# A change to a kernel

A Trainium2 kernel in raw Bass. Each change is traced through the code before it is run; then its result is given, and at the end why.

## The inputs

From the reference program:

~~~python
D_MODEL = 1024
BATCH = 1
SEQ = 256
DEPTH = 2
GRID_W = 64
CTX_LEN = 256
HEAD_DIM = 64
ATTN_SCALE = HEAD_DIM ** -0.5
CONV_A_CH = D_MODEL // 2
CONV_A_WIDTH = 31
CONV_B_CH = D_MODEL // 2
CONV_B_WIDTH = 3
CONV_SPLITS = [CONV_A_CH, 2 * CONV_A_CH, 2 * CONV_A_CH + CONV_B_CH, 2 * CONV_A_CH + 2 * CONV_B_CH]
CONV_IN_COLS = 2 * CONV_A_CH + 3 * CONV_B_CH
CONV_OUT_ROWS = CONV_A_CH + CONV_B_CH
GQA_Q_HEADS = (D_MODEL // 2) // HEAD_DIM
GQA_KV_HEADS = GQA_Q_HEADS // 4
NA_HEADS = (D_MODEL // 2) // HEAD_DIM
NA_WIN_ROWS = 8
NA_WIN_COLS = 16
Q_BLOCK = 128
ROPE_THETA = 10000.0
ROPE_AXIS_DIM = HEAD_DIM // 2
Q_COLS_C = GQA_Q_HEADS * HEAD_DIM
KV_COLS_C = GQA_KV_HEADS * HEAD_DIM
COLS_D = NA_HEADS * HEAD_DIM
ATTN_SPLITS = [Q_COLS_C, Q_COLS_C + KV_COLS_C, Q_COLS_C + 2 * KV_COLS_C,
               Q_COLS_C + 2 * KV_COLS_C + COLS_D, Q_COLS_C + 2 * KV_COLS_C + 2 * COLS_D]
ATTN_IN_COLS = Q_COLS_C + 2 * KV_COLS_C + 3 * COLS_D
N_GROUPS = 4
DEPTH_2 = 1
def setup_inputs(seed=0):
    out = dict(first_inputs(seed))
    for name, value in second_inputs(seed + 1).items():
        if name != "x":
            out[name + "_2"] = value
    return out
def setup_inputs(seed=0):
    import zlib
    import numpy as np
    out = dict(_drawn_inputs(seed))
    spreads = {}
    factors = {'ctx': 5.836,
     'ada_b': 4.859,
     'conv_a_dw_b': 8.0,
     'conv_a_ln_g': 8.0,
     'conv_a_ln_b': 8.0,
     'q_norm_g': 8.0,
     'k_norm_g': 8.0,
     'na_rel_bias': 8.0,
     'router_b1': 8.0,
     'router_b2': 8.0,
     'b_mod_2': 5.639,
     'norm1_g_2': 6.861,
     'ssm_a_re_2': 64.0,
     'ssm_a_im_2': 64.0,
     'ssm_log_dt_2': 64.0,
     'ssm_b_re_2': 64.0,
     'ssm_b_im_2': 64.0,
     'ssm_c_re_2': 64.0,
     'ssm_c_im_2': 64.0,
     'b_ssm_glu_2': 47.168,
     'kv_norm_g_2': 8.0,
     'idx_k_norm_g_2': 8.0,
     'norm2_g_2': 3.901}
    for name, (base, spread) in spreads.items():
        noise = np.random.default_rng([zlib.crc32(name.encode()), seed]).standard_normal(out[name].shape)
        drawn = base * np.exp(spread * noise) if base else spread * noise
        out[name] = jnp.asarray(drawn.astype(out[name].dtype))
    for name, factor in factors.items():
        out[name] = (out[name] * factor).astype(out[name].dtype)
    return out
~~~

## The kernel

This version passes the check below. Parts that the changes do not touch are left out, as marked.

~~~python
from contextlib import ExitStack
import numpy as np
import concourse.bass as bass
from concourse import mybir
ALU = mybir.AluOpType
ACT = mybir.ActivationFunctionType
F32 = mybir.dt.float32
F32R = mybir.dt.float32r
I32 = mybir.dt.int32
AX = mybir.AxisListType.X
P = 128
D = 1024
KD = D // P
SEQ = 256
TOK = 2 * SEQ
# ... lines 16 to 20 left out
CAP = 32
MOST = NE + 2 * TOK // CAP
RING = 6
SLOT = 4096
FFN = 2816
KF = FFN // P
PIECES = 36
EARLY = 4
EARLY_SUMMED = (4, 5, 6)
# ... lines 30 to 36 left out
TAPS = 31
# ... lines 38 to 48 left out
GELU_C = float(np.sqrt(2.0 / np.pi))
PARAM = dict(cond=16, cond2=8, ada_b0=48, ada_b1=48, b_mod=48, ln1_g=16, ln1_b=16, ln2_g=16, ln2_b=16,
# ... lines 51 to 53 left out
CONST = dict(ident=128, before=128, iota=SEQ, cos=64, sin=64, window=64, causal=512, rev=32, rev4=4, parity=2)
def places(widths):
    at, out = 0, {}
    for name, width in widths.items():
        out[name] = (at, width)
        at += width
    return out, at
PARAM_AT, PARAM_W = places(PARAM)
# ... lines 62 to 64 left out
        self.sem, self.n = sem, 0
# ... lines 66 to 68 left out
def weight_chunks(w):
    def rows(ap, c0, c1, k0=0, k1=None):
        v = ap.rearrange("(k p) n -> p k n", p=P)
        return v[:, k0:(k1 or v.shape[1]), c0:c1]
    def cols(ap, edges):
        return [rows(ap, a, b) for a, b in zip(edges, edges[1:])]
# ... lines 75 to 81 stand in the diff
    part = cols(w["attn_w_in"][0], [0, 512, 768, 1280, 1792, 2304])
    attn = iter([part[2]] + part[:2] + part[3:] + cols(w["attn_w_out"][0], [0, 512, 1024]))
    middle = [next(attn) if p is None else pieces[p] for p in MIDDLE]
    w_in = cols(w["w_in_2"][0], [0, 512, 1024, 1476, 1988, 2500, 3012, 3524])
    nothing = [None] * 2
    after = nothing + pieces[28:31] + w_in[:1] + nothing + w_in[1:5] + nothing + w_in[5:] + pieces[31:35]
    after += cols(w["w_ssm_glu_2"][0], [0, 1024, 2048])
    after += cols(w["w_attn_proj_2"][0], [0, 1024]) + pieces[35:] + cols(w["w_out_2"][0], [0, 512, 1024])
    edges = list(range(0, FFN, 512)) + [FFN]
    for a, b in zip(edges, edges[1:]):
        after += [rows(w["w_ffn_gate_2"][0], a, b), rows(w["w_ffn_up_2"][0], a, b)]
    after += [rows(w["w_ffn_down_2"][0], 0, D, k, min(k + 4, KF)) for k in range(0, KF, 4)]
    return before, middle, after
def two_blocks(nc, w, out):
    before, middle, after = weight_chunks(w)
    per_moe = 3 * NE
    start = {"before": 0, "moe0": len(before), "middle": len(before) + per_moe}
    start["moe1"] = start["middle"] + len(middle)
    start["after"] = start["moe1"] + per_moe
    with ExitStack() as ctx:
# ... lines 102 to 105 left out
        def rounded(name, of, first, width):
            return nc.alloc_sbuf_tensor_at(name, [P, width], F32R, offset=where[of] + 4 * first)
        where, widths = {}, {}
        sems = {}
        def sem(name):
            if name not in sems:
                sems[name] = ctx.enter_context(nc.semaphore(name))
            return sems[name]
# ... lines 114 to 124 left out
        mods = sb("mods", 96 + 96 + 48)
# ... lines 126 to 130 left out
        V_BANKS, A_BANKS = bank[:4], bank[4:]
        def v3(t, off, a, b):
            return t[:, off:off + a * b].rearrange("p (a b) -> p a b", a=a)
        def v4(t, off, a, b, c):
            return t[:, off:off + a * b * c].rearrange("p (a b c) -> p a b c", a=a, b=b)
        def pr(name, i=0, n=None):
            a, width = PARAM_AT[name]
            return par[:, a + i:a + (width if n is None else i + n)]
# ... lines 139 to 141 left out
        X = v3(x_t, 0, KD, TOK)
        H = v3(h_t, 0, KD, TOK)
# ... lines 144 to 146 left out
        MOD = [v3(mods, 0, 48, 2), v3(mods, 96, 48, 2), v3(mods, 192, 48, 1)]
        def mod(i, part, k, src):
            return MOD[i][:, part * 8 + k, src:src + 1]
        def chunk(n, k, cols):
            return v3(ring, (n % RING) * SLOT, k, cols)
        v_full, v_free, a_full, a_free = sem("v_full"), sem("v_free"), sem("a_full"), sem("a_free")
        slot_loaded = [sem(f"slot_loaded{i}") for i in range(RING)]
        marks = {}
        read_by = {}
        def conv_chunk(j):
# ... lines 157 to 163 stand in the diff
                return conv_chunk(5) + 2 + p - 12
            if p < 28:
                return start["middle"] + MIDDLE.index(p)
            return start["after"] + (2 + p - 28 if p < 31 else 16 + p - 31 + 3 * (p == 35))
        cond_pad, cond2_pad = v3(sm, 72, KD, 32), v3(par, PARAM_AT["c_im"][0], KD, 32)
        cond_kept = v3(par, PARAM_AT["rw"][0], KD, 32)
        def piece_rows(p):
            if p in (21, 22, 23):
                return b3[:, 5632 + P * (p - 21):5760 + P * (p - 21)]
            at = 5504 + P * (p // 2 if p < EARLY else p % 2) if p < 12 else (3584 + P * (p % 4) if p >= 28 else P * (p % 6))
            return b3[:, at:at + P]
        tok_in = v3(b12, 0, 4, D)
# ... lines 176 to 179 left out
        ya_pad, cb_pad = v4(b3, 0, 4, 2, PW), v4(b3, 4 * 2 * PW, 4, 2, QW)
# ... lines 181 to 184 left out
        acc = H
        h_tok = v3(b12, 0, 4, D)
# ... lines 187 to 198 left out
        slot_id, lane = b3[:, 5812:5813], sm[:, 26:27]
        n_chunks, key, later = [b3[:, 3616 + 40 * i:3649 + 40 * i] for i in range(3)]
        ahead, here, product, base_diag = [b3[:, 3744 + 32 * i:3776 + 32 * i] for i in range(4)]
# ... lines 202 to 251 left out
        def _(pe):
            lane = {"v": 0, "a": 0}
            def group(which, emit, b=None):
                n = lane[which]
                full, free, banks = (v_full, v_free, V_BANKS) if which == "v" else (a_full, a_free, A_BANKS)
                if n >= 4:
                    pe.wait_ge(free, n - 3)
                emit(banks[n % 4]).then_inc(full, 1)
                lane[which] = n + 1
            def taken():
                pe.wait_ge(v_free, lane["v"])
                if lane["a"]:
                    pe.wait_ge(a_free, lane["a"])
            left_out = [start["after"] + j for j, c in enumerate(after) if c is None]
            def loaded(n):
                loads = n // RING + 1 - sum(m < n and m % RING == n % RING for m in left_out)
                pe.wait_ge(slot_loaded[n % RING], 16 * loads)
            def done_with(n):
                read_by[n] = (lane["v"], lane["a"])
            def mark(name):
                marks[name] = (lane["v"], lane["a"])
            def sum_k(o, lhs, rhs, nk, parts=()):
                for k in range(nk):
                    for event, count in parts(k) if parts else ():
                        pe.wait_ge(sem(event), count)
                    last = pe.matmul(o, lhs(k), rhs(k), start=(k == 0), stop=(k == nk - 1))
                return last
            def channel_out(n, lanes, rhs, nk, ncols, ntok, parts=()):
                loaded(n)
                wt = chunk(n, nk, ncols)
# ... lines 282 to 286 left out
            def token_out(n, which, lhs, tiles, ncols, parts=()):
                loaded(n)
                wt = chunk(n, KD, ncols)
# ... lines 290 to 303 left out
            def to_four_banks(src, ntok):
                pe.wait_ge(v_free, lane["v"])
                spread_four(V_BANKS, src, ntok // 4, v_full)
                lane["v"] += 4
            def norm_sum(name, event, ones, parts):
                def emit(b):
                    for k, part in enumerate(parts):
                        pe.wait_ge(sem(f"{name}_{event}"), k + 1)
# ... lines 312 to 328 left out
            def transposes(b, pieces):
                for o, i in pieces:
                    last = pe.transpose(b[0:i.shape[-1], o:o + i.shape[0]], i, ident[0:i.shape[0], 0:i.shape[0]])
                return last
            def turn_state_weights(j):
                group("a", lambda b: transposes(b, [(P * i, s5w(4 * j + i)) for i in range(4)]))
            def moe(layer, tiles, pieces=((), (), ())):
                n0 = start[f"moe{layer}"]
                ntok = tiles * P
                half = ntok // 2
                def logits(b):
                    rw = par[:, PARAM_AT["rw"][0] + 288 * layer:]
                    for k in range(KD):
                        for event, count in made_by(2 * layer, k):
                            pe.wait_ge(sem(event), count)
# ... lines 344 to 353 left out
                pe.wait_ge(v_free, lane["v"])
                group("v", lambda b: transposes(b, [(P * c, logit_t[:, c * P:(c + 1) * P]) for c in range(tiles // 2)]))
                for i in range(2 * tiles):
                    t, half = i // 2, i % 2
# ... lines 358 to 377 left out
                            pe.matmul(v3(b, NE, tiles - 1, NE), cn("before"), sel[:, 1:tiles, :], start=False, stop=False)
# ... lines 379 to 422 left out
                pe.wait_ge(a_free, lane["a"])
                rows = value_rows.rearrange("p t n -> p (t n)")
# ... lines 425 to 428 left out
                def combine(n, half):
# ... lines 430 to 432 left out
                    pe.wait_ge(s["part_added"], n * KD + 4 * half + 8)
# ... lines 434 to 443 left out
                with pe.Fori(0, NE // 2) as pair:
                    for j in range(2):
                        e = pair * 2 + j
                        cs = [n0 + 3 * j + i for i in range(3)]
                        wg, wu, wd = chunk(cs[0], KD, HID), chunk(cs[1], KD, HID), chunk(cs[2], 4, D)
                        lower, upper = (bound[0], bound[1]) if j == 0 else (bound[1], bound[2])
                        with pe.Fori(lower, upper):
                            n = pe.snap(chunk_no)
                            pe.reg_add(chunk_no, chunk_no, 1)
                            def expert_loaded(i):
                                pe.wait_ge(slot_loaded[cs[i] % RING], pair * 16 + 16 * (cs[i] // RING + 1))
# ... lines 455 to 474 left out
                                pe.reg_load(bound[1], cum[0:1, bass.ds(e + 2, 1)])
                            expert_loaded(2)
                            pe.wait_ge(s["hid_ready"], n + 1)
                            pe.wait_ge(s["y_taken"], n + 1)
                            four_lanes(bank[2], hid_t.rearrange("p (k s) -> p k s", k=4), wd, 4, 256).then_inc(s["y_full"], 1)
# ... lines 480 to 491 stand in the diff
                loaded(n)
                wt = chunk(n, KD, 512)
                c = cond_pad if p < 21 else cond_kept if p < 24 else cond2_pad
                def emit(b):
                    for k in range(KD):
                        for j in range(4):
                            last = pe.matmul(b[32 * j:32 * j + 32, 0:P], c[:, k, :], wt[:, k, j * P:(j + 1) * P],
                                             start=(k == 0), stop=(k == KD - 1), tile_position=(0, 32 * j))
                    return last
                group("a", emit)
                done_with(n)
                mark(f"piece{p}")
            def turn_piece(p):
                pe.wait_ge(a_free, marks[f"piece{p}"][1])
                group("a", lambda b: transposes(b, [(0, piece_rows(p))]))
            def turn_pieces(ps):
                for p in ps:
                    pe.wait_ge(a_free, marks[f"piece{p}"][1])
                group("a", lambda b: transposes(b, [(P * i, piece_rows(p)) for i, p in enumerate(ps)]))
            def piece_step(p):
# ... lines 512 to 546 stand in the diff
                pe.wait_ge(sem("early_summed"), 2 * i + 2)
                def emit(b):
                    for j in range(4):
                        for src in range(2):
                            last = pe.matmul(b[:, 2 * j + src:2 * j + src + 1], wt[src][:, j * P:(j + 1) * P],
                                             ones_c[:, 0:1], start=True, stop=True)
                    return last
                group("v", emit)
                done_with(n)
            p = EARLY + len(EARLY_SUMMED)
            for j, which in enumerate("vaava"):
                n = conv_chunk(j)
                loaded(n)
                wt = chunk(n, KD, 512)
                for m in range(4):
                    if j:
# ... lines 563 to 569 stand in the diff
                    if j == 1 and m in (0, 2, 3):
                        early_sum((0, 2, 3).index(m))
                    if (j, m) in ((1, 3), (2, 1), (2, 3), (3, 1), (3, 3)):
                        piece_step(p)
                        p += 1
            turn_piece(11)
            mark("pieces")
            n = conv_chunk(5)
# ... lines 578 to 583 left out
            wt = chunk(n, KD, 512)
            pe.wait_ge(a_free, lane["a"])
            for m in range(4):
                for k in range(4, KD):
                    pe.matmul(A_BANKS[(lane["a"] + m) % 4][:, :], wt[:, k, m * P:(m + 1) * P], conv_y[:, k, :],
# ... lines 589 to 591 left out
            for m in range(4):
                def first_branch(b):
                    for k in range(4):
                        if m == 0:
                            pe.wait_ge(sem("conv_ya"), k + 1)
                        last = pe.matmul(b[:, :], wt[:, k, m * P:(m + 1) * P], conv_y[:, k, :], start=False, stop=(k == 3))
                    return last
                group("a", first_branch)
            done_with(n)
            channel_out(n + 1, "a", lambda k: conv_y[:, k, :], KD, 512, TOK)
            mark("y_conv")
# ... lines 603 to 670 left out
            for u in range(18):
# ... lines 672 to 675 left out
                if u == 2:
                    pe.wait_ge(a_free, lane["a"])
# ... lines 678 to 703 left out
            pe.wait_ge(a_free, lane["a"])
            mark("states_in")
            channel_out(n, "a", lambda k: U[:, k, :], KD, 512, SEQ, lambda k: [("u1_ready", k + 1)])
            pe.wait_ge(a_free, lane["a"])
# ... lines 708 to 760 left out
            def glu(j, m):
                if m == 0:
                    loaded(n + 20 + j)
                wt = chunk(n + 20 + j, 4, 1024)
# ... lines 765 to 780 left out
            def latent_score(u):
                h, t = u // 2, u % 2
                pe.wait_ge(v_free, marks[f"latent_query{h}"][0])
# ... lines 784 to 795 left out
            def latent_out(h):
                p0 = HD * (h % 2)
                pe.wait_ge(v_free, marks[f"mix{2 * h + 1}"][0])
# ... lines 799 to 828 left out
            pe.wait_ge(a_free, lane["a"])
# ... lines 830 to 835 left out
            for j in range(6):
                cols = min(512, FFN - 512 * j)
# ... lines 838 to 857 left out
            for c in range(4):
                wt = down_chunk(c)
# ... lines 860 to 878 left out
        def _(dv):
            step = Count(sem("dve_step"))
            taken = Count(v_free)
            def done():
                if step.n:
                    dv.wait_ge(step.sem, step.n)
                if taken.n:
                    dv.wait_ge(v_free, taken.n)
            def full():
                dv.wait_ge(v_full, taken.n + 1)
                return V_BANKS[taken.n % 4]
            def do(ins):
                step(ins)
                done()
# ... lines 893 to 905 left out
            def modulate(i, part, event, source=None, ks=range(KD)):
                for k in ks:
                    if source:
                        dv.wait_ge(sem(source), k + 1)
                    ins = dv.tensor_scalar(H[:, k, 0:SEQ], X[:, k, 0:SEQ], mod(i, part + 1, k, 0), mod(i, part, k, 0),
                                           ALU.mult, ALU.add)
                    ins.then_inc(sem(event), 1)
# ... lines 913 to 919 left out
            def modulate_scaled(norm, i, part, event, ks):
                for k in ks:
                    if k < KD - 1:
                        dv.wait_ge(sem(f"ln{norm}_scaled"), k + 2)
                    else:
                        dv.wait_ge(v_free, taken.n)
                    dv.tensor_scalar(H[:, k, 0:SEQ], X[:, k, 0:SEQ], mod(i, part + 1, k, 0), mod(i, part, k, 0),
                                     ALU.mult, ALU.add).then_inc(sem(event), 1)
# ... lines 928 to 932 left out
            def four_taken(ins):
                taken.n += 4
                return ins.then_inc(v_free, 4)
# ... lines 936 to 949 left out
            def moe(layer, tiles, prepare=None):
# ... lines 951 to 1006 left out
                if layer == 0:
# ... lines 1008 to 1037 left out
                    dv.sem_inc(v_free, 3)
# ... lines 1039 to 1059 left out
                own, both = picks[:, :, 0:tiles], v4(picked, 0, 2, tiles, CAP)
# ... lines 1061 to 1064 left out
                def place_tokens(n):
                    dv.wait_ge(s["picked"], n * 2 + 1)
                    tt(both, cn("iota", 0, CAP).unsqueeze(1).unsqueeze(1).broadcast_to([P, 2, tiles, CAP]),
                       own.unsqueeze(3).broadcast_to([P, 2, tiles, CAP]), ALU.is_equal).then_inc(s["picked"], 1)
# ... lines 1069 to 1080 left out
                def add_parts(n, half):
                    for j in range(4):
                        dv.wait_ge(s["part_full"], n * KD + 4 * half + j + 1)
                        a_ = acc[:, 2 * j + half, 0:ntok]
# ... lines 1085 to 1104 left out
            def residual(i, y, ntok, source, first):
                ready = Count(sem(f"ln{i}_ready"))
                for k in range(KD):
                    dv.wait_ge(source, first + k + 1)
                    ready(dv.scalar_tensor_tensor(X[:, k, 0:ntok], X[:, k, 0:ntok], ALPHA, y[:, k, 0:ntok],
                                                  ALU.mult, ALU.add))
            def block_norm(i, ntok):
                centre_and_scale(f"ln{i}", X[:, :, 0:ntok], KD, ntok)
            dv.memset(ones_d[:, :], 1.0 / D).then_inc(sem("ones"), 1)
            dv.memset(ones_m[:, :], 1.0 / 512).then_inc(sem("ones"), 1)
            dv.memset(ones_c[:, :], 1.0).then_inc(sem("ones"), 1)
            dv.memset(eps["ln"], LN_EPS).then_inc(sem("ones"), 1)
            dv.memset(eps["rms"], RMS_EPS).then_inc(sem("ones"), 1)
            step(dv.memset(cond_pad, 0.0))
# ... lines 1119 to 1141 stand in the diff
                dv.wait_ge(slot_loaded[n % RING], 16 * (n // RING + 1))
                second = second_sum[i]
                for k in range(KD):
                    for src, o in ((1, second), (0, wt[:, 0, :])):
                        c = cond_s[:, k, src:src + 1]
                        if k == 0:
                            step(dv.tensor_scalar(o, wt[:, 0, :], c, None, ALU.mult))
                            continue
                        dv.wait_ge(step.sem, step.n - 1 + (1 - src if k == KD - 1 else 0))
                        ins = dv.scalar_tensor_tensor(o, wt[:, k, :], c, o, ALU.mult, ALU.add)
# ... lines 1152 to 1155 left out
            def take_early(i):
                b = full()
                at = 4 * EARLY_SUMMED[i]
                taken(dv.tensor_copy(MOD[0][:, at:at + 4, :], v3(b, 0, 4, 2)))
# ... lines 1160 to 1162 left out
            do(dv.tensor_reduce(lane, b12[:, 4096:4224], AX, ALU.add))
            do(dv.tensor_scalar(sm[:, 27:28], lane, 1.0 / CAP, 0.5 - 0.5 / CAP, ALU.mult, ALU.subtract))
            do(dv.tensor_scalar(sm[:, 27:28], sm[:, 27:28], ROUND, ROUND, ALU.add, ALU.subtract))
            do(dv.scalar_tensor_tensor(lane, sm[:, 27:28], -float(CAP), lane, ALU.mult, ALU.add))
            step(dv.tensor_scalar(pick[:, :], lane.broadcast_to([P, P]), 0.0, None, ALU.is_equal))
# ... lines 1168 to 1171 left out
            do(dv.tensor_scalar(order[:, NE:NE + 1], lane, 2.0, 4096.0, ALU.is_lt, ALU.mult))
            do(tt(order[:, NE:NE + 1], order[:, NE:NE + 1], lane, ALU.subtract))
            step(dv.tensor_scalar(by_rank, lane, 2.0, None, ALU.is_ge))
            step(dv.scalar_tensor_tensor(first_two, lane, 2.0, lane, ALU.is_lt, ALU.mult))
            do(dv.tensor_scalar(order[:, NE:NE + 1], order[:, NE:NE + 1], float(NE), None, ALU.add))
# ... lines 1177 to 1192 left out
            for tap in range(TAPS):
                for m in range(4):
                    o = a_val[:, m, :].rearrange("p (s n) -> p s n", s=2)
                    src = ya_pad[:, m, :, tap:tap + SEQ]
                    wt = pr("dwa", m * TAPS + tap, 1)
# ... lines 1198 to 1202 left out
                    else:
                        dv.wait_ge(step.sem, step.n - 3 + m)
                        dv.scalar_tensor_tensor(o, src, wt, o, ALU.mult, ALU.add).then_inc(sem("cln_ready"), 1)
# ... lines 1206 to 1213 left out
            for tap in range(3):
                for m in range(4):
                    o = a_sig[:, m, :].rearrange("p (s n) -> p s n", s=2)
                    src = cb_pad[:, m, :, tap:tap + SEQ]
                    wt = pr("dwb", m * 3 + tap, 1)
# ... lines 1219 to 1227 left out
            dv.wait_ge(a_free, marks["pieces"][1])
# ... lines 1229 to 1232 left out
            dv.tensor_copy(st[:, 0:1], mods[:, 0:1]).then_inc(sem("mods_ready"), 1)
# ... lines 1234 to 1244 left out
            residual(1, H, TOK, sem("y_moe0"), 0)
# ... lines 1246 to 1293 left out
            at = 0
# ... lines 1295 to 1303 left out
            dv.tensor_scalar(st[:, 0:at], st[:, 0:at], 1.0 / HD, RMS_EPS, ALU.mult, ALU.add).then_inc(sem("head_stats"), 1)
# ... lines 1305 to 1352 left out
            dv.tensor_copy(cond2_pad[:, :, 2:3], cond2_s.unsqueeze(2)).then_inc(sem("s5_expanded"), 1)
# ... lines 1354 to 1360 left out
            def stat(i, u):
                at = 64 + 8 * i + 2 * (u % 4)
# ... lines 1363 to 1430 left out
            for m in range(4):
                first = marks["states_in"][1]
                dv.wait_ge(a_full, first + m + 1)
                dv.tensor_copy(xs_t[:, m, :], A_BANKS[(first + m) % 4][:, 0:SEQ]).then_inc(a_free, 1)
            dv.wait_ge(a_free, first + 4)
            scan, gelu = Count(sem("scan_done")), Count(sem("y_gelu"))
            def run_states(i):
                z = turned[i % 2]
                cos_t, sin_t = phases[i]
                both = lambda a: a.unsqueeze(2).broadcast_to([P, 4, 2, SEQ])
# ... lines 1441 to 1476 left out
            def dsa_variances():
                sq = pr("b_im", 0, 384)
                at = [0, 128, 192, 320]
# ... lines 1480 to 1593 left out
            first = marks["y_block2"][1] - 8
            for k in range(KD):
                dv.wait_ge(a_full, first + k + 1)
# ... lines 1597 to 1603 left out
            for k in range(KD):
# ... lines 1605 to 1608 left out
                dv.tensor_scalar(U[:, k, :], X2[:, k, :], pr("final", k, 1), None, ALU.mult).then_inc(sem("x_gained"), 1)
# ... lines 1610 to 1617 left out
        def _(ac):
            taken = Count(a_free)
            def full():
                ac.wait_ge(a_full, taken.n + 1)
                return A_BANKS[taken.n % 4]
            def act(o, i, f, **kw):
                return ac.activation(o, i, f, **kw)
            def modulate(i, part, event, source=None, ks=range(KD)):
                for k in ks:
                    if source:
                        ac.wait_ge(sem(source), k + 1)
                    ins = act(H[:, k, SEQ:TOK], X[:, k, SEQ:TOK], ACT.Identity, scale=mod(i, part + 1, k, 1),
                              bias=mod(i, part, k, 1))
                    ins.then_inc(sem(event), 1)
            def square(name, z, nk, sq, source):
                for k in range(nk):
                    if source == f"{name}_centred" and k == nk - 1:
                        ac.wait_ge(v_free, marks[f"{name}_mean"][0])
# ... lines 1636 to 1646 left out
            def scaled(name, k, nk):
                if k < nk - 1:
                    ac.wait_ge(sem(f"{name}_scaled"), k + 2)
                else:
                    ac.wait_ge(v_free, marks[f"{name}_inverse"][0])
# ... lines 1652 to 1657 left out
            def modulate_scaled(norm, i, part, event):
                for k in range(KD):
                    scaled(f"ln{norm}", k, KD)
                    for src in range(2):
                        if src or k < 2:
                            cols = slice(src * SEQ, (src + 1) * SEQ)
                            ins = act(H[:, k, cols], X[:, k, cols], ACT.Identity, scale=mod(i, part + 1, k, src),
                                      bias=mod(i, part, k, src))
                    ins.then_inc(sem(event), 1)
            def shift(name, i_shift, event):
                for k in range(KD):
                    scaled(name, k, KD)
                    act(U[:, k, :], U[:, k, :], ACT.Identity, bias=mod(2, i_shift, k, 0)).then_inc(sem(event), 1)
            def given_to_vector(n):
                taken.n += n
            def gated(i, part, ntok, o):
                for m in range(KD):
                    b = full()
                    for src in range(ntok // SEQ):
                        ins = act(o[:, m, src * SEQ:(src + 1) * SEQ], b[:, src * SEQ:(src + 1) * SEQ], ACT.Copy,
                                  scale=mod(i, part, m, src))
                    taken(ins)
            def moe(layer, tiles, pieces=((), (), ())):
# ... lines 1681 to 1684 left out
                for i in range(2 * tiles):
                    b, t, half = full(), i // 2, i % 2
                    rows = h_tok[:, t, 512 * half:512 * half + 512].rearrange("p (m k q) -> p m q k", m=2, k=KD)
# ... lines 1688 to 1717 left out
                for t in range(tiles):
                    ins = act(value_rows[:, t, :], b[:, 0:P], ACT.Copy, scale=ones_m[:, t:t + 1])
                taken(ins)
                for i in range(4):
                    b = full()
                    taken(act(spread[:, i, 0:ntok], b[:, 0:ntok], ACT.Copy))
                act(y_sb, cn("iota"), ACT.Copy, scale=0.0).then_inc(s["y_taken"], 1)
                ac.wait_ge(sem(f"table_ready{layer}"), 1 if layer else 2)
                total = ac.value_load(cum[0:1, NE:NE + 1], min_val=1, max_val=MOST)
                with ac.Fori(0, total) as n:
# ... lines 1728 to 1730 left out
                    act(y_sb, bank[2][:, 0:256], ACT.Copy).then_inc(s["y_taken"], 1)
                fetch_root()
                if layer == 0:
                    ac.wait_ge(sem("moe_done0"), 1)
                    for k in range(KD):
                        for src in range(2):
                            cols = slice(src * SEQ, (src + 1) * SEQ)
                            ins = act(H[:, k, cols], acc[:, k, cols], ACT.Copy, scale=mod(0, 5, k, src))
                        ins.then_inc(sem("y_moe0"), 1)
            first = PARAM_AT["ada_b1"][0]
            ac.dma_start(par[:, 0:first], w["params"][:, 0:first]).then_inc(sem("params"), 16)
# ... lines 1742 to 1744 left out
            act(sm[:, 0:16], pr("cond"), ACT.Silu).then_inc(sem("cond_ready"), 1)
            act(cond2_s, pr("cond2"), ACT.Silu).then_inc(sem("cond_ready"), 1)
            ac.wait_ge(sem("dve_step"), 2)
            ac.wait_ge(sem("cond_ready"), 2)
            act(cond_pad[:, :, 0:2], cond_s, ACT.Copy).then_inc(sem("cond_padded"), 1)
            act(cond_pad[:, :, 2:3], cond2_s.unsqueeze(2), ACT.Copy).then_inc(sem("cond_padded"), 1)
            def take_tokens(ks):
# ... lines 1752 to 1758 stand in the diff
                b = full()
                taken(act(MOD[i][:, at:at + 4, :], v3(b, 0, 4, 32)[:, :, c:c + width], ACT.Copy))
            def take_piece(p):
                b = full()
                taken(act(piece_rows(p), b[:, 0:P], ACT.Copy))
            def piece_step(p):
# ... lines 1765 to 1781 stand in the diff
            for j, (dst, f) in enumerate(((None, None), (a_sig, ACT.Sigmoid), (c_gate, ACT.Copy), (None, None),
                                          (b_gate, ACT.Copy))):
                for m in range(4):
                    if dst is not None:
                        b = full()
                        taken(act(dst[:, m, :], b[:, :], f))
# ... lines 1788 to 1790 left out
            take_turned(11)
            ac.wait_ge(sem("consts"), 32)
            fetch_root()
            take_mean(TOK)
            square("cln", a_val, 4, cln_sq, "cln_centred")
            root("cln_", TOK)
            for m in range(4):
                scaled("cln", m, 4)
                act(a_val[:, m, :], a_val[:, m, :], ACT.Silu, scale=pr("cln_g", m, 1), bias=pr("cln_b", m, 1)) \
                    .then_inc(sem("conv_ya"), 1)
            ac.wait_ge(sem("mods_ready"), 3)
            fetch_root()
            gated(0, 2, TOK, H)
            norm_stats(0, TOK)
            modulate_scaled(0, 0, 3, "h2_a0")
            moe(0, 4, ROUTER0)
            take_piece(18)
            take_piece(19)
            norm_stats(1, TOK, lambda: take_piece(20))
            modulate_scaled(1, 1, 0, "h_a1")
            act(dt, pr("log_dt"), ACT.Exp).then_inc(sem("dt_ready"), 1)
            for m in range(4):
                b = full()
                taken(act(qd_t[:, m, :], b[:, 0:SEQ], ACT.Copy))
            b = full()
            for i, p in enumerate(NORM1[:2]):
                ins = act(MOD[1][:, 4 * (p - 12):4 * (p - 12) + 4, :], v3(b, P * i, 4, 32)[:, :, 0:2], ACT.Copy)
            taken(ins)
            take_turned(NORM1[2])
            ac.wait_ge(sem("angle_ready"), 1)
            act(mag, ta, ACT.Exp).then_inc(sem("angle_done"), 1)
            act(sinv, turn, ACT.Sin, scale=TWO_PI).then_inc(sem("angle_done"), 1)
            act(cosv, cosv, ACT.Sin, scale=TWO_PI).then_inc(sem("angle_done"), 1)
            ac.wait_ge(sem("head_stats"), 1)
            act(st[:, 36:60], st[:, 0:24], ACT.Sqrt).then_inc(sem("head_stats"), 1)
            for m in range(4):
                b = full()
                taken(act(kd_t[:, m, :], b[:, :], ACT.Copy))
            for t in range(4):
                b = full()
                taken(act(vd_tok[:, t, :], b[:, :], ACT.Copy))
            def exponentials(u):
                for i in range(2):
# ... lines 1834 to 1839 left out
                    at = 2 * (u % 4) + i
                    act(prob[u % 3][i], bank[2 * (u % 2) + i][:, :], ACT.Exp, scale=SCALE, bias=st[:, 72 + at:73 + at],
                        accum_out=st[:, 80 + at:81 + at]).then_inc(sem("exp_done"), 1)
            exponentials(0)
            for u in range(17):
# ... lines 1845 to 1850 left out
                for i in range(2):
# ... lines 1852 to 1854 left out
                    act(prob_t[i].rearrange("p k n -> p (k n)"), bank[4 + i][:, :], ACT.Copy).then_inc(sem("pt_taken"), 1)
# ... lines 1856 to 1894 left out
            def phase(i):
                cos_t, sin_t = phases[i]
                ac.wait_ge(sem("phase_ready"), i + 1)
                act(sin_t, sin_t, ACT.Sin, scale=TWO_PI).then_inc(sem("phase_done"), 1)
                act(cos_t, cos_t, ACT.Sin, scale=TWO_PI).then_inc(sem("phase_done"), 1)
            def gelu_tanh(i):
                ac.wait_ge(sem("gelu_arg"), i + 1)
                act(gelu_t, gelu_t, ACT.Tanh, scale=GELU_C).then_inc(sem("gelu_tanh"), 1)
# ... lines 1903 to 1919 left out
            for t in range(2):
                b, cols = full(), slice(t * P, (t + 1) * P)
# ... lines 1922 to 1969 left out
            for m in range(KF):
                b = full()
                if m >= 4:
                    ac.wait_ge(v_free, marks["ffn"][0] + m - 3)
# ... lines 1974 to 1980 left out
            for t in range(2):
                act(fin[:, t, 512:1024], bank[3 + t][:, :], ACT.Copy, scale=st[:, 8 + t:9 + t]).then_inc(sem("fin_a"), 1)
        @block.gpsimd
        def _(po):
            step = Count(sem("pool_step"))
            def do(ins):
                step(ins)
                po.wait_ge(step.sem, step.n)
            def gain(i, j, ntok, name):
                for k in range(KD):
                    for event, count in made_by(i, k):
                        po.wait_ge(sem(event), count)
                    po.tensor_scalar(X[:, k, 0:ntok], X[:, k, 0:ntok], pr(f"{name}_g", 8 * j + k, 1),
                                     pr(f"{name}_b", 8 * j + k, 1), ALU.mult, ALU.add).then_inc(sem(f"x_normed{i}"), 1)
            for layer, tiles in ((0, 4), (1, 2)):
# ... lines 1996 to 2007 left out
                with po.Fori(0, total) as n:
# ... lines 2009 to 2013 left out
                    po.tensor_scalar(slot_id, slot_id, float(CAP), None, ALU.add).then_inc(weigh_step, 1)
# ... lines 2015 to 2019 left out
                if layer == 0:
# ... lines 2021 to 2023 left out
                    for h in range(HEADS):
                        po.wait_ge(sem("bias_in"), 16 * 2 * HEADS)
                        z = bias[h].rearrange("p (r c) -> p r c", r=6)
                        ins = po.tensor_tensor(z, z, cn("window").unsqueeze(1).broadcast_to([P, 6, 64]), ALU.add)
# ... lines 2028 to 2032 left out
            for i in range(4):
                cos_t, sin_t = phases[i]
                it = cn("iota").unsqueeze(1).broadcast_to([P, 4, SEQ])
                th = turn[:, 4 * i:4 * i + 4].unsqueeze(2).broadcast_to([P, 4, SEQ])
# ... lines 2037 to 2042 left out
            po.wait_ge(sem("gate_open"), 1)
            po.tensor_tensor(val, val, sig, ALU.mult).then_inc(sem("gated_ssm"), 1)
            po.wait_ge(sem("gated_ssm"), 1)
            po.tensor_tensor(sga, sga, val, ALU.mult).then_inc(sem("gated_ssm"), 1)
        @block.sync
# ... lines 2048 to 2058 stand in the diff
                for j, src in enumerate(chunks[first:], first):
                    n = start[name] + j
                    if n >= RING:
                        v, a = read_by[n - RING]
                        sp.wait_ge(v_full, v)
                        if a:
                            sp.wait_ge(a_full, a)
                    load(n, src)
            def load_bias():
                sp.wait_ge(v_full, marks["heads_turned"][0])
                sp.wait_ge(a_full, marks["heads_turned"][1])
                for h in range(HEADS):
                    for rr in range(2):
                        src = w["row_bias"][h, :, 1 - rr:7 - rr, :].rearrange("q r c -> q (r c)")
                        sp.dma_start(bias[h][64 * rr:64 * rr + 64, :], src).then_inc(sem("bias_in"), 16)
            def experts(layer):
# ... lines 2075 to 2078 left out
                for j in range(6):
                    v, a = read_by[n0 + j - RING]
                    sp.wait_ge(v_full, v)
                    if a:
                        sp.wait_ge(a_full, a)
                    load(n0 + j, ws[j % 3][j // 3])
                sp.wait_ge(sem(f"table_ready{layer}"), 1 if layer else 2)
                finished = [sem(f"{k}{layer}") for k in ("gate_full", "up_full", "y_full")]
                with sp.Fori(1, NE // 2) as pair:
                    for j in range(2):
                        done = sp.value_load(cum[0:1, bass.ds(pair * 2 + (j - 1), 1)], min_val=1, max_val=MOST)
                        expert = pair * 2 + j
                        if layer == 0:
                            expert = sp.value_load(expert_at[0:1, bass.ds(pair * 2 + j, 1)], min_val=0, max_val=NE - 1)
                        for i in range(3):
                            c = n0 + 3 * j + i
                            sp.wait_ge(finished[i], done)
                            src = ws[i][bass.ds(expert, 1)].rearrange("e p k n -> (e p) k n")
                            sp.dma_start(chunk(c, src.shape[1], src.shape[2]), src).then_inc(slot_loaded[c % RING], 16)
                total = [sp.value_load(cum[0:1, i:i + 1], min_val=1, max_val=MOST) for i in (NE - 1, NE)]
                return total, finished
            def after_experts(layer, name, chunks):
                total, finished = experts(layer)
                for j in range(RING):
                    if chunks[j] is None:
                        continue
                    sp.wait_ge(finished[j % 3], total[j // 3])
                    load(start[name] + j, chunks[j])
                straight_from(name, chunks, RING)
            def straight_from(name, chunks, first):
                for j in range(first, len(chunks)):
                    n = start[name] + j
                    if chunks[j] is None:
                        continue
                    if chunks[j - RING] is None:
                        sp.wait_ge(sem("scan_done"), 8)
                    else:
                        v, a = read_by[n - RING]
                        sp.wait_ge(v_full, v)
# ... lines 2118 to 2130 stand in the diff
            straight_from("middle", middle, 14)
            after_experts(1, "after", after)
            o = out[0].rearrange("(t p) d -> p t d", p=P)
            for t in range(2):
                sp.wait_ge(sem("fin_v"), t + 1)
                sp.wait_ge(sem("fin_a"), t + 1)
                sp.dma_start(o[:, t, :], fin[:, t, :]).then_inc(sem("stored"), 16)
            sp.wait_ge(sem("stored"), 32)
_WHOLE = ["x", "ctx", "ada_w", "w_mod_2", "conv_w_in", "conv_w_out", "attn_w_in", "attn_w_out",
          "expert_w_gate", "expert_w_up", "expert_w_down", "w_in_2", "w_ssm_glu_2", "w_attn_proj_2", "w_out_2",
          "w_ffn_gate_2", "w_ffn_up_2", "w_ffn_down_2"]
def packed_params(a):
    def cols(v):
        return v.reshape(-1, P).T
    def rows(v):
        return np.broadcast_to(v.reshape(1, -1), (P, v.size))
# ... lines 2147 to 2152 left out
    parts = dict(
        cond=np.stack([cols(a["c"]), cols(a["c_ctx"])], 2).reshape(P, 16), cond2=cols(a["c_2"]),
        ada_b0=cols(a["ada_b"][0]), ada_b1=cols(a["ada_b"][1]), b_mod=cols(a["b_mod_2"]),
        ln1_g=cols(a["ln1_g"]), ln1_b=cols(a["ln1_b"]), ln2_g=cols(a["ln2_g"]), ln2_b=cols(a["ln2_b"]),
        dw_b=cols(a["conv_a_dw_b"]), cln_g=cols(a["conv_a_ln_g"]), cln_b=cols(a["conv_a_ln_b"]),
        dwa=taps(a["conv_a_dw_w"]), dwb=taps(a["conv_b_dw_w"]),
        norm1=cols(a["norm1_g_2"]), norm2=cols(a["norm2_g_2"]), final=cols(a["final_g_2"]),
        ssm_d=cols(a["ssm_d_2"]), b_glu=cols(a["b_ssm_glu_2"]),
# ... lines 2161 to 2164 left out
        kv_g=rows(a["kv_norm_g_2"]), ki_g=rows(a["idx_k_norm_g_2"]), q_g=rows(a["q_norm_g"]), k_g=rows(a["k_norm_g"]),
# ... lines 2166 to 2171 left out
def packed_consts():
# ... lines 2173 to 2180 left out
    first = np.clip(qc - 8, 0, grid_w - 16)[:, None]
# ... lines 2182 to 2203 left out
~~~

## The check

Each version is built for the chip and then run in the instruction-level simulator with its race detector on. The run must end, and the outputs must be finite and agree with the reference within bounds. A version can fail by a data race, a semaphore race, a deadlock, NaN or inf, wrong values, a read of memory that it has not written, or a refusal by the build. The simulator fills memory that was never written with NaN and refuses most reads of bytes that still belong to an earlier tile.

## Change 1, to the kernel above

~~~diff
--- before.py
+++ after.py
@@ -75,7 +75,8 @@
     six = list(range(0, 6 * D + 1, 512))
     pieces = cols(w["ada_w"][0], six) + cols(w["ada_w"][1], six) + cols(w["w_mod_2"][0], six)
     conv = cols(w["conv_w_in"][0], range(0, 2561, 512))
-    before = [pieces[0], pieces[2], conv[0], pieces[1], pieces[3]] + pieces[EARLY:EARLY + 2]
+    quarters = [[rows(w["ada_w"][0], at + 256 * q, at + 256 * q + 256) for at in (0, D)] for q in range(EARLY)]
+    before = quarters[:2] + [conv[0]] + quarters[2:] + pieces[EARLY:EARLY + 2]
     for j, c in enumerate((1, 3, 4, 2), 1):
         before += [conv[c]] + (pieces[EARLY + 2 * j:EARLY + 2 * j + 2] if j < 4 else [])
     before += cols(w["conv_w_out"][0], [0, 512, 1024]) + pieces[12:18]
@@ -157,7 +158,7 @@
             return EARLY + 3 * j - (j == 5) * 2 if j else 2
         def piece_chunk(p):
             if p < EARLY:
-                return (0, 3, 1, 4)[p]
+                return (0, 1, 3, 4)[p]
             if p < 12:
                 return EARLY + 3 * ((p - EARLY) // 2) + 1 + (p - EARLY) % 2
             if p < 18:
@@ -480,12 +481,12 @@
                 combine(total, 0)
                 combine(total, 1)
             pe.wait_ge(sem("params"), 32)
-            pe.wait_ge(sem("x_in"), 64)
             pe.wait_ge(sem("ones"), 5)
-            def turn_tokens(ks):
-                for k in ks:
-                    group("va"[k % 2], lambda b: transposes(b, [(P * t, tok_in[:, t, k * P:(k + 1) * P]) for t in range(4)]))
-            turn_tokens(range(4))
+            def turn_tokens(q):
+                pe.wait_ge(sem(f"quarter{q}" if q else "x_in"), (32, 64, 64, 48)[q])
+                for k in (2 * q, 2 * q + 1):
+                    group("a", lambda b: transposes(b, [(P * t, tok_in[:, t, k * P:(k + 1) * P]) for t in range(4)]))
+            turn_tokens(0)
             pe.wait_ge(sem("cond_padded"), 2)
             def piece(p):
                 n = piece_chunk(p)
@@ -512,35 +513,36 @@
                 piece(p)
                 if p not in (EARLY + len(EARLY_SUMMED), LATENT[0]):
                     turn_piece(p - 1)
-            def early_pieces(a, b):
-                piece(a)
-                piece(b)
-                turn_piece(a)
-                turn_piece(b)
-            early_pieces(0, 2)
-            mark("mods_low")
-            pe.wait_ge(sem("x_high"), 64)
-            turn_tokens(range(4, KD))
-            n, first = conv_chunk(0), lane["v"]
-            pe.wait_ge(sem("conv_low"), 16)
-            wt = chunk(n, KD, 512)
-            for m in range(4):
-                pe.wait_ge(v_free, first + m - 3)
-                for k in range(4):
+            def early_piece(q):
+                pe.wait_ge(sem(f"quarter{q}"), (16, 64, 64, 48)[q])
+                piece(q)
+            def early_turn(q):
+                turn_piece(q)
+                mark(f"mods{q}")
+            def conv_quarter(b, q, m):
+                for k in (2 * q, 2 * q + 1):
                     if m == 0:
                         pe.wait_ge(sem("h_v0"), k + 1)
                         pe.wait_ge(sem("h_a0"), k + 1)
-                    pe.matmul(V_BANKS[(first + m) % 4][:, :], wt[:, k, m * P:(m + 1) * P], H[:, k, :],
-                              start=(k == 0), stop=False)
-            early_pieces(1, 3)
-            mark("mods")
-            def high_half(b, wt, m):
-                for k in range(4, KD):
-                    if m == 0:
-                        pe.wait_ge(sem("h_v0"), k + 1)
-                        pe.wait_ge(sem("h_a0"), k + 1)
-                    last = pe.matmul(b[:, :], wt[:, k, m * P:(m + 1) * P], H[:, k, :], start=False, stop=(k == KD - 1))
+                    last = pe.matmul(b[:, :], conv0[:, k, m * P:(m + 1) * P], H[:, k, :], start=(k == 0), stop=(k == KD - 1))
                 return last
+            early_piece(0)
+            early_turn(0)
+            turn_tokens(1)
+            conv0, first = chunk(conv_chunk(0), KD, 512), lane["v"]
+            for q in range(3):
+                if q == 0:
+                    pe.wait_ge(sem("conv_in"), 16)
+                for m in range(4):
+                    if q == 0 and first + m > 3:
+                        pe.wait_ge(v_free, first + m - 3)
+                    conv_quarter(V_BANKS[(first + m) % 4], q, m)
+                    if m == 1:
+                        early_piece(q + 1)
+                    if m == 2:
+                        early_turn(q + 1)
+                if q < 2:
+                    turn_tokens(q + 2)
             def early_sum(i):
                 n = piece_chunk(EARLY_SUMMED[i])
                 wt = [chunk(n, KD, 512)[:, 0, :], second_sum[i]]
@@ -563,7 +565,7 @@
                         group(which, lambda b: sum_k(b[:, :], lambda k: wt[:, k, m * P:(m + 1) * P],
                                                      lambda k: H[:, k, :], KD))
                     else:
-                        group(which, lambda b: high_half(b, wt, m))
+                        group(which, lambda b: conv_quarter(b, 3, m))
                     mark(f"conv{j}_{m}")
                     if m == 3:
                         done_with(n)
@@ -1119,23 +1121,17 @@
             step(dv.memset(b3[:, :], 0.0))
             dv.wait_ge(sem("params"), 32)
             done()
-            def take_tokens(ks):
-                for k in ks:
-                    b = full()
-                    taken(dv.tensor_copy(X[:, k, :], b[:, :]))
-            take_tokens((0, 2))
-            for half, event in enumerate(("mods_low", "mods")):
-                dv.wait_ge(a_free, marks[event][1])
+            for q in range(EARLY):
+                dv.wait_ge(a_free, marks[f"mods{q}"][1])
                 for part in range(2):
-                    at = 8 * part + 4 * half
-                    m = MOD[0][:, at:at + 4, :]
-                    do(dv.scalar_tensor_tensor(m, m, float(part), pr("ada_b0", at, 4).unsqueeze(2).broadcast_to([P, 4, 2]),
-                                               ALU.add, ALU.add))
+                    at = 8 * part + 2 * q
+                    m = MOD[0][:, at:at + 2, :]
+                    step(dv.scalar_tensor_tensor(m, m, float(part), pr("ada_b0", at, 2).unsqueeze(2).broadcast_to([P, 2, 2]),
+                                                 ALU.add, ALU.add))
+                done()
                 dv.tensor_copy(st[:, 0:1], mods[:, 0:1]).then_inc(sem("mods_ready"), 1)
-                dv.wait_ge(sem("mods_ready"), half + 1)
-                modulate(0, 0, "h_v0", ks=range(4 * half, 4 * half + 4))
-                if half == 0:
-                    take_tokens((4, 6))
+                dv.wait_ge(sem("mods_ready"), q + 1)
+                modulate(0, 0, "h_v0", ks=(2 * q, 2 * q + 1))
             def early_sum(i):
                 n = piece_chunk(EARLY_SUMMED[i])
                 wt = chunk(n, KD, 512)
@@ -1752,7 +1748,11 @@
                 for k in ks:
                     b = full()
                     taken(act(X[:, k, :], b[:, :], ACT.Copy))
-            take_tokens((1, 3))
+            take_tokens((0, 1))
+            def take_quarter(q):
+                b = full()
+                both = MOD[0][:, 0:16, :].rearrange("p (s k) c -> p s k c", s=2)[:, :, 2 * q:2 * q + 2, :]
+                taken(act(both, v4(b, 0, 2, 2, 32)[:, :, :, 0:2], ACT.Copy))
             def take_turned(p):
                 i, c, width = (p // 12, 0, 2) if p < 24 else (2, 2, 1)
                 at = 4 * (p % 12)
@@ -1765,17 +1765,13 @@
                 take_piece(p)
                 if p not in (EARLY + len(EARLY_SUMMED), LATENT[0]):
                     take_turned(p - 1)
-            for half in range(2):
-                for p in (half, half + 2):
-                    take_piece(p)
-                for p in (half, half + 2):
-                    take_turned(p)
-                ac.wait_ge(sem("mods_ready"), half + 1)
-                ac.wait_ge(v_free, 2 + 2 * half)
+            for q, ahead in enumerate(((2, 3), (4, 5), (6, 7), ())):
+                take_piece(q)
+                take_quarter(q)
+                ac.wait_ge(sem("mods_ready"), q + 1)
                 ac.wait_ge(a_free, taken.n)
-                modulate(0, 0, "h_a0", ks=range(4 * half, 4 * half + 4))
-                if half == 0:
-                    take_tokens((5, 7))
+                modulate(0, 0, "h_a0", ks=(2 * q, 2 * q + 1))
+                take_tokens(ahead)
             ac.dma_start(par[:, first:], w["params"][:, first:]).then_inc(sem("consts"), 16)
             ac.dma_start(con[:, P:], w["consts"][:, P:]).then_inc(sem("consts"), 16)
             p = EARLY + len(EARLY_SUMMED)
@@ -2048,11 +2044,11 @@
         def _(sp):
             x_rows = w["x"][0].rearrange("(t p) d -> p t d", p=P)
             c_rows = w["ctx"][0].rearrange("(t p) d -> p t d", p=P)
-            def load_tokens(cols, event):
-                for t in range(2):
-                    sp.dma_start(tok_in[:, t, cols], x_rows[:, t, cols]).then_inc(sem(event), 16)
-                    sp.dma_start(tok_in[:, 2 + t, cols], c_rows[:, t, cols]).then_inc(sem(event), 16)
-            load_tokens(slice(0, 512), "x_in")
+            def load_tokens(q):
+                cols = slice(256 * q, 256 * q + 256)
+                event = sem(f"quarter{q}" if q else "x_in")
+                sp.dma_start(tok_in[:, 0:2, cols], x_rows[:, :, cols]).then_inc(event, 16)
+                sp.dma_start(tok_in[:, 2:4, cols], c_rows[:, :, cols]).then_inc(event, 16)
             def load(n, src):
                 sp.dma_start(chunk(n, src.shape[1], src.shape[2]), src).then_inc(slot_loaded[n % RING], 16)
             def straight(name, chunks, first=0):
@@ -2118,13 +2114,15 @@
                         if a:
                             sp.wait_ge(a_full, a)
                     load(n, chunks[j])
-            load(0, before[0])
-            load(1, before[1])
-            load_tokens(slice(512, D), "x_high")
-            sp.dma_start(chunk(2, KD, 512)[:, 0:4, :], before[2][:, 0:4, :]).then_inc(sem("conv_low"), 16)
-            load(3, before[3])
-            load(4, before[4])
-            sp.dma_start(chunk(2, KD, 512)[:, 4:KD, :], before[2][:, 4:KD, :]).then_inc(slot_loaded[2], 16)
+            for q in range(EARLY):
+                load_tokens(q)
+                n = piece_chunk(q)
+                shift, scale = before[n]
+                sp.dma_start(chunk(n, KD, 512)[:, :, 0:256], shift).then_inc(sem(f"quarter{q}"), 16)
+                sp.dma_start(chunk(n, KD, 512)[:, :, 256:512], scale).then_inc(slot_loaded[n], 16)
+                ks = slice(2 * q, 2 * q + 2)
+                sp.dma_start(chunk(2, KD, 512)[:, ks, :], before[2][:, ks, :]) \
+                    .then_inc((sem("conv_in"), sem("quarter1"), sem("quarter2"), slot_loaded[2])[q], 16)
             straight("before", before, 5)
             after_experts(0, "middle", middle[:14])
             load_bias()
~~~

### Trace

1. Hunks in order.
- weight_chunks: `quarters` holds four pairs (shift, scale) of 256 columns of ada_w; `before` becomes [q0, q1, conv0, q2, q3] + pieces[4:6].
- piece_chunk: p<4 maps to (0,1,3,4).
- PE head: `turn_tokens(q)` waits x_in or quarter{q}, then two "a" groups.
- PE: `early_piece`, `early_turn`, `conv_quarter`, and a loop over q replace the half scheme; V banks are held open for the conv.
- PE conv0: the last quarter goes through group("v").
- DVE: four mods quarters, modulate of k 2q and 2q+1; token copies dropped.
- ACT: take_tokens((0,1)), `take_quarter`, new loop.
- SP: load_tokens(q), piece quarters and conv0 row quarters, semaphores x_in, quarter0..3, conv_in, slot_loaded.

2. SP increments per semaphore. load_tokens(0): x_in += 32. q=0: shift → quarter0 +16; scale → slot_loaded[0] +16; conv rows k 0,1 → conv_in +16. q=1: tokens → quarter1 +32; shift +16; conv rows +16 on quarter1: total 64; scale → slot_loaded[1]. q=2: quarter2 the same, 64; scale → slot_loaded[3]. q=3: tokens 32 + shift 16 = 48 on quarter3; scale → slot_loaded[4]; conv rows → slot_loaded[2] +16.
PE waits: turn_tokens uses (32,64,64,48)[q] with x_in for q=0: 32. early_piece uses (16,64,64,48). Each waits for the full total, so no intermediate value of a shared semaphore is relied on. The Trainium skill's DMA page warns that two DMAs in flight sharing a semaphore can fill each other's count; only a full total is safe, and these are full totals.

3. Does the loading of each slot satisfy `loaded(n)`? For n=0,1,3,4: n//6+1 = 1, wait 16 on slot_loaded. Slot 2: conv_quarter q=3 at j=0 follows `loaded(n)` with n=2: 16. Good: the last conv rows. Rows of q=1,2 are covered by quarter1, quarter2, waited in early_piece(1), (2), but conv q=1 must come after those: turn_tokens(1) precedes the loop and waits quarter1 = 64; q=1 conv is later. turn_tokens(2) runs at the end of q=0 trip and early_piece(2) within q=1; q=2 conv follows. conv q=0 waits conv_in 16. Ordered.

4. Is chunk 5 loading etc. disturbed? `straight("before", before, 5)` loads n=5 with no wait, then n=6 waits read_by[0], n=7 read_by[1], n=8 read_by[2], set by done_with. piece(p) calls done_with(n) with n=piece_chunk(p)=0,1,3,4. Chunk 2 done_with at j=0, m=3. Block order: the sync block is traced last, so read_by is filled. `len(before)`: 2+1+2+2=7, as before, so conv_chunk indices hold. before[2] is conv[0]; before[0],[1],[3],[4] are pairs unpacked as `shift, scale`, and n=piece_chunk(q) hits exactly them. `middle` uses `pieces[p]`, unaffected. Whether SP sees piece_chunk: it is defined in two_blocks. Good.

5. Weight layout. Shift: rows(ada_w[0], 256q, 256q+256) → columns 0..255 of the slot; scale: 1024+256q → 256..511. piece does four col tiles j of 128: j=0: shift k-block 2q, j=1: shift 2q+1, j=2: scale 2q, j=3: scale 2q+1. Output at partitions 32j, free 0:P. piece_rows(q) is 128 partitions by 128; transposing gives b[0:128, 32j + source]. take_quarter reads v4(b,0,2,2,32)[:, :, :, 0:2]: [s, kk, c], offset 64s+32kk+c. Matches j = 2s+kk. Destination MOD[0][:, 0:16, :] viewed (s k) with k=8: s=0 → indices 0..7 shift, s=1 → 8..15 scale; k in 2q..2q+1. modulate uses mod(i, part+1, k) as scale and mod(i, part, k) as shift with part 0: indices k and 8+k. Right. `v4` on a PSUM bank slices b[:, 0:128] and views it as for an SBUF tensor; v3(b,...) is used in kept code. The ACT operand has partition plus 3 dims, [2,2,2] on both sides; the ISA layout on the SBUF page is 4-D, so it is legal.

6. `rearrange("p (s k) c -> p s k c", s=2)` on an AP of MOD[0][:, 0:16, :]: strides s=16, k=2, c=1. Expressible.

7. PE "a" group order against ACT consumption. PE issue: T0,T1 (tokens k0,k1), piece0, turn0, T2,T3, then q=0 trip: after m=1 piece1, after m=2 turn1; after the trip T4,T5; q=1: piece2, turn2; T6,T7; q=2: piece3, turn3; then no more turns. ACT: take_tokens(0,1); q=0: take_piece0, take_quarter0, modulate, tokens 2,3; q=1: piece1, quarter1, modulate, tokens 4,5; and so on; last ahead is (). The sequences agree: indices 0,1 tokens, 2 piece0, 3 turn0, 4,5 tokens, 6 piece1, 7 turn1, 8,9, 10, 11, 12,13, 14, 15. Total 16 both sides.
Does turn_piece's emission match? `turn_piece(p)` waits a_free ≥ marks["piece{p}"][1], then one group. Piece0 mark: lane a = 3 after its group; a_free ≥ 3 means ACT copied piece0 rows. Good.

8. "v" lane: formerly token groups used "v" for even k (4 in all); now lane["v"]=0 at the conv, `first`=0. The guard `first + m > 3` is false for m 0..3; V_BANKS[0..3] untouched earlier, so no wait is needed. At j=0 the group("v") uses n=0..3 with n>=4 false, banks[n%4] = V_BANKS[m]: same as (first+m)%4. The accumulations start at q=0,k=0 with start=True in each bank; each bank has one group open. The DVE's `taken` starts at 0 for v_free, consistent: previously it took four token groups, now none. Marks v are trace counts, so they shift with it. Is any hard-coded v count left? The ACT `ac.wait_ge(v_free, 2+2*half)` was dropped. A head wait elsewhere in the DVE uses taken.n. A Python note: if marks of v are used as "m - 3" offsets, they are relative.

9. Who consumes the conv0 v groups? "vaava", DVE's own `full()`, at taken.n=0 → V_BANKS[0]. In between, early_sum uses group "v" at j==1; order as before. Bank parity: 4 fewer groups in v, and a had 4 token groups + 8 = 12, now 8+8=16. Shift by 4 in both, so banks mod 4 are unchanged for absolute bank references such as bank[2] or exponentials.

10. a-lane waits at the start: group a with n≥4 waits a_free ≥ n-3: index 4 waits 1, etc. Deadlock? Trace ACT: mods quarter0 → a_free 4; DVE waits a_free ≥ marks["mods0"][1] = 4, does the biases, increments mods_ready to 1, ACT waits mods_ready ≥ 1. mods_ready is incremented only by DVE copies: st copy after done, value q+1. Later "mods_ready" ≥ 3 in kept ACT code: `ac.wait_ge(sem("mods_ready"), 3)` before `gated(0, 2, TOK, H)`. Previously the head raised it to 2 and the pieces-time copy `dv.tensor_copy(st[:, 0:1], mods[:, 0:1]).then_inc(sem("mods_ready"), 1)` (after waiting marks["pieces"]) raised it to 3. Now the head raises it to 4, and the later copy to 5. So the ACT wait of 3 is met after quarter 2, and no longer waits for the later bias adds.

11. What does that lose? The later DVE code: `dv.wait_ge(a_free, marks["pieces"][1])`, then left-out lines 1229 to 1232 and the tensor_copy. Those lines presumably finish the rest of MOD[0] (adding ada_b0, and +1 to scale) for parts 2 onward: gated(0, 2, ...) reads mod(0, 2, m, src) = MOD[0] index 16+m. EARLY_SUMMED = 4,5,6 puts raw sums at 16..27 through take_early; only parts 0 and 1 get their bias in the head. So the bias for part 2 is added somewhere before the third increment.

12. Does another path order ACT's gated after that DVE work? gated reads full() on a_full: the "a" groups of conv_w_out on PE. PE waits conv_ya (produced by ACT), the conv_y second branch (DVE, in left-out lines and around taps 0..2), and a_free.ACT produces conv_ya itself. On DVE the order printed is the 31-tap loop, the 3-tap loop, then `dv.wait_ge(a_free, marks["pieces"][1])`, the hidden four lines, the copy. The conv_y branch k=4..7 is finished by the 3-tap section, before the bias work. conv_ya rests on cln statistics, whose scale DVE gives; where centre_and_scale("cln") sits is left out, but it would have to come after the copy to order anything. The only printed link from the bias adds to `gated` is mods_ready, and its threshold is stale: 3 is now reached when quarter 2 is done, long before.

13. Remaining places. DVE modulate q reads X of k=2q, 2q+1: q=1 waits marks["mods1"][1] = 8, covering token indices 4 and 5; q=3 waits 16. Bias adds use step and then done(), so the copy and modulate follow their completion; the two adds write disjoint columns. piece_rows(0) and (1) share 5504: take_piece(1) follows take_quarter(0), whose a_full came from the transpose reading piece 0, so that reuse is ordered. h_v0 and h_a0 reach 8 each; conv_quarter waits k+1 at m=0. In trip q=0, the PE wait for h at k=0 needs ACT's modulate 0, which precedes ACT's tokens 2,3; T2,T3 were already issued, and no cycle arises. q=1 needs modulate 1, fed by turn1, issued in trip 0 after m=2: no cycle.

14. Weighing. Loads, banks, layouts and group order close. The fault is the mods_ready count: four head increments instead of two, while `ac.wait_ge(sem("mods_ready"), 3)` stays. ACT's read of MOD[0] part 2 in `gated(0, 2, TOK, H)` then stands unordered with DVE's bias adds on the same bytes. The hidden lines 1229 to 1232 leave a small doubt. On a schedule where DVE happens to be early the values would still be right, so the forecast is a data race reported by the detector rather than wrong values.

Verdict before the run: it fails with a data race (chance of passing: 12 in 100).

### Result

The version failed with a data race.

~~~text
RaceCondition: Single-core race (core 0)
READ(mods_60) without proper synchronization with prior op WRITE(mods_60) which is DVE instruction #260, but this READ is only synchronized with DVE instructions through #259.
Prior Instruction I-5683 : DVE TensorTensor wait:S[a_free]>=38 out=[dt.float32@mods_60_set+32:[[240, 128], [1, 64]]] in=[dt.float32@mods_60_set+32:[[240, 128], [1, 64]], dt.float32@par_54_set+40:[[3488, 128], [1, 32], [0, 2]]] op=AluOpType.add  update:S[dve_step]++1
Current Instruction I-8084 : ACT Activation wait:S[a_full]>=41 out=[dt.float32@h_t_51_set:[[4096, 128], [1, 256]]] in=[dt.float32@bank_set+2048:[[4096, 128], [1, 256]], 0, dt.float32@mods_60_set+32:[[240, 128], [1, 1]], 0] func=ActivationFunctionType.Copy 
~~~

## Trying a fix

Steps 10 and 14 found it. DVE instruction #260, I-5683, adds ada_b0 to mods columns 32 to 95; I-8084 is `gated`. Its wait of 3 must again mean the later copy, so the head's first two counts move to another semaphore, which also preserves any left-out threshold.

~~~diff
--- before.py
+++ after.py
@@ -1130,6 +1130,7 @@
                                                  ALU.add, ALU.add))
                 done()
-                dv.tensor_copy(st[:, 0:1], mods[:, 0:1]).then_inc(sem("mods_ready"), 1)
-                dv.wait_ge(sem("mods_ready"), q + 1)
+                ready = sem("mods_first" if q < 2 else "mods_ready")
+                dv.tensor_copy(st[:, 0:1], mods[:, 0:1]).then_inc(ready, 1)
+                dv.wait_ge(ready, q % 2 + 1)
                 modulate(0, 0, "h_v0", ks=(2 * q, 2 * q + 1))
             def early_sum(i):
@@ -1769,5 +1770,5 @@
                 take_piece(q)
                 take_quarter(q)
-                ac.wait_ge(sem("mods_ready"), q + 1)
+                ac.wait_ge(sem("mods_first" if q < 2 else "mods_ready"), q % 2 + 1)
                 ac.wait_ge(a_free, taken.n)
                 modulate(0, 0, "h_a0", ks=(2 * q, 2 * q + 1))
~~~

Quarters 0 and 1 raise `mods_first` to 1 and 2; quarters 2 and 3 raise `mods_ready` to 1 and 2, and the copy after the later bias adds makes 3. The kept ACT wait then covers I-5683. DVE waits for each of its increments in the head, so their order holds. One more semaphore is used. The main risk is a second fault behind this one, since the run stopped before the expert loops. Chance of passing: 86 in 100.

The patched version passed the check.

The pass confirms that ACT's scale read now follows the bias adds; the patched version was not run on a chip. The patch cures the race and keeps all four quarters, at the cost of one more semaphore. That the later copy follows the bias adds was a guess at left-out lines, which the pass supports. "must again mean the later copy" is too strong: the wait needed only a count that this copy alone completes.

## Why change 1 failed

The deciding rule is in the Trainium skill's architecture page: engines run independently and synchronize only through semaphores. A wait names a count, not an instruction. Before the change the head loop made two increments, so the third, and with it ACT's wait of 3, belonged to the copy after the bias adds. A chip could gate with modulation values lacking their bias (not run).

The trace in hindsight. The forecast was right, and step 10 decided it. Steps 10 to 12 rested on left-out lines: that no unseen line increments `mods_ready`, that the bias adds of the later parts stand before the copy, and that cln work does not order them. The message settles the last point, since ACT is synchronized only through #259, and it shows that #260 adds from `ada_b0`. The pass of the patched version agrees with the other two. Step 12 asked too much in saying that the cln work would have to come after the copy to order anything: work after the bias adds would have been enough, and the message shows none that does so. The "+1 to scale" in step 11 was a guess at left-out lines; the named instruction is a plain add. The count of 38 agrees with the code: 16 head groups, 12 conv groups and 10 piece groups.

To carry over. When a change alters how many times a loop increments a semaphore, recount every later wait on that semaphore, including those in unchanged code on other engines, and check which increment each constant now names.
